# A change to a kernel

A Trainium2 kernel in raw Bass. Each change is traced through the code before it is run; then its result is given, and at the end why.

## The inputs

From the reference program:

~~~python
D_MODEL = 2048
BATCH = 1
SEQ = 256
DEPTH = 2
HEAD_DIM = 128
N_HEADS = D_MODEL // HEAD_DIM
A_Q_HEADS = N_HEADS // 2
A_KV_HEADS = A_Q_HEADS // 4
A_HALF_WINDOW = 128
B_HEADS = N_HEADS - A_Q_HEADS
B_CONFIGS = ((128, 1), (512, 4), (2048, 16))
C_HEADS = N_HEADS
GRID_W = 64
NA_KH = 8
NA_KW = 16
RMS_EPS = 1e-5
NEG = -1e30
A_Q_COLS = A_Q_HEADS * HEAD_DIM
A_KV_COLS = A_KV_HEADS * HEAD_DIM
B_COLS = B_HEADS * HEAD_DIM
AB_WIDTH = A_Q_COLS + B_COLS
AB_SPLITS = (A_Q_COLS,
             A_Q_COLS + A_KV_COLS,
             A_Q_COLS + 2 * A_KV_COLS,
             A_Q_COLS + 2 * A_KV_COLS + B_COLS,
             A_Q_COLS + 2 * A_KV_COLS + 2 * B_COLS,
             A_Q_COLS + 2 * A_KV_COLS + 3 * B_COLS)
AB_IN_COLS = A_Q_COLS + 2 * A_KV_COLS + 3 * B_COLS + AB_WIDTH
C_WIDTH = C_HEADS * HEAD_DIM
C_IN_COLS = 4 * C_WIDTH
DEPTH_2 = 1
POOL_WINDOWS = (2, 4, 8, 16)
POOL_GROUPS = 4
POOL_GROUP_DIM = D_MODEL // 16
GDN_HEAD_DIM = 128
GDN_CONV = 4
def setup_inputs(seed=0):
    out = dict(first_inputs(seed))
    for name, value in second_inputs(seed + 1).items():
        if name != "x":
            out[name + "_2"] = value
    return out
def setup_inputs(seed=0):
    import zlib
    import numpy as np
    out = dict(_drawn_inputs(seed))
    spreads = {}
    factors = {'ln_ab': 7.675,
     'sink_a': 4.877,
     'ln_c': 8.0,
     'rpb_c': 4.262,
     'norm1_w_2': 3.823,
     'pool_b_2': 64.0,
     'gdn_norm_w_2': 23.605,
     'lru_conv_b_2': 10.573,
     'lru_ba_2': 200.0,
     'lru_bx_2': 198.16,
     'norm2_w_2': 12.386,
     'final_norm_w_2': 22.687,
     'pool_scale_2': 7.782}
    for name, (base, spread) in spreads.items():
        noise = np.random.default_rng([zlib.crc32(name.encode()), seed]).standard_normal(out[name].shape)
        drawn = base * np.exp(spread * noise) if base else spread * noise
        out[name] = __import__('jax').numpy.asarray(drawn.astype(out[name].dtype))
    for name, factor in factors.items():
        out[name] = (out[name] * factor).astype(out[name].dtype)
    return out
~~~

## The kernel

This version passes the check below. Parts that the changes do not touch are left out, as marked.

~~~python
from contextlib import ExitStack
import concourse.bass as bass
from concourse import mybir
F32, FR = mybir.dt.float32, mybir.dt.float32r
ALU, ACT, AX_X = mybir.AluOpType, mybir.ActivationFunctionType, mybir.AxisListType.X
P = 128
S = 256
D = 2048
NT = S // P
NK = D // P
PANEL = 512
QK = 4
# ... lines 13 to 21 left out
POOL_G = 4
FFN_GROUPS = 3
N_AB, N_OUT, N_C, N_IN2, N_FFN = 13, 4, 16, 10, 12
AT_AB = 0
AT_OUT_AB = AT_AB + N_AB
AT_C = AT_OUT_AB + N_OUT
AT_OUT_C = AT_C + N_C
AT_IN2 = AT_OUT_C + N_OUT
AT_OUT2 = AT_IN2 + N_IN2
# ... lines 31 to 42 left out
U0, Q0, K0, V0, Z0, XR0, GR0, CONV0, SPARE0 = 0, 4, 10, 16, 22, 28, 34, 40, 58
SQ0 = CONV0 + 6
PR_LN_AB, PR_LN_C, PR_N1, PR_N2 = 0, 16, 32, 48
PR_LRU_CONV, PR_LRU_CB, PR_BA, PR_BX, PR_LAM, PR_PB, PR_PS, PR_GN = 64, 88, 94, 100, 106, 112, 116, 120
# ... lines 47 to 49 left out
PR_END = PR_FFN_CONV + 144
M_LEVEL, M_NAT, M_T, M_LE, M_GT, M_ONES, M_POOLW = 0, 7, 8, 9, 10, 11, 12
class Chain:
    def __init__(self, eng, sem):
        self.eng, self.sem, self.n = eng, sem, 0
    def then(self, ins):
        self.n = self.n + 1
        return ins.then_inc(self.sem, 1)
    def wait(self):
        self.eng.wait_ge(self.sem, self.n)
    def link(self, ins):
        self.then(ins)
        self.wait()
def program(nc, a):
    ctx = ExitStack()
    with ctx:
        def sb(name, shape, dt=F32):
            return ctx.enter_context(nc.sbuf_tensor(name, shape, dt))
        def sem(name):
            return ctx.enter_context(nc.semaphore(name))
        resid = sb("resid", [P, NT, D])
        act_hi = sb("act_hi", [P, NK, S], FR)
        act_lo = sb("act_lo", [P, NK, S], FR)
# ... lines 73 to 76 left out
        ident = sb("ident", [P, P])
        params = sb("params", [P, PR_END])
        sinks = sb("sinks", [P, HEADS])
        small = sb("small", [P, 256])
        gates = sb("gates", [P, 172])
        with nc.sbuf_tensor("proj", [P, 64, S], F32) as proj:
# ... lines 83 to 86 left out
        acc = ctx.enter_context(nc.psum_tensor("acc", [P, 2, 2 * PANEL], F32))
        aux = ctx.enter_context(nc.psum_tensor("aux", [P, 4, PANEL], F32))
        rpb_rows = a["rpb_rows"]
        x_landed = sem("x_landed")
        const_landed = sem("const_landed")
        raw_landed = [sem(f"raw_landed{c}") for c in range(4)]
        hi_ready, lo_ready, w_used = sem("hi_ready"), sem("lo_ready"), sem("w_used")
        evacuated = sem("evacuated")
        squares, squares_of_f, x_f_ready, resid_normed = (
            sem(n) for n in ("squares", "squares_of_f", "x_f_ready", "resid_normed"))
        var_ready, std_ready, norm_ready = sem("var_ready"), sem("std_ready"), sem("norm_ready")
        turned, hi_act, lo_act = sem("turned"), sem("hi_act"), sem("lo_act")
        params_turned, params_ready = sem("params_turned"), sem("params_ready")
        z_ready = sem("z_ready")
        staged, stage_open = sem("staged"), sem("stage_open")
        v_turned, v_ready = sem("v_turned"), sem("v_ready")
        scores_ready, biased, neg_max, probs_exp = sem("scores_ready"), sem("biased"), sem("neg_max"), sem("probs_exp")
        probs_ready, probs_turned, probs_out = sem("probs_ready"), sem("probs_turned"), sem("probs_out")
        o_ready, o_out, gated, y_hi, y_lo = (sem(n) for n in ("o_ready", "o_out", "gated", "y_hi", "y_lo"))
        bias_landed = [sem(f"bias_landed{b}") for b in range(2)]
        rpb_landed = [sem(f"rpb_landed{b}") for b in range(2)]
        rpb_spread, bias_masked, mask_landed = sem("rpb_spread"), sem("bias_masked"), sem("mask_landed")
        lnf_landed, mid_landed, gates_landed = sem("lnf_landed"), sem("mid_landed"), sem("gates_landed")
        act_chain, dve_chain, pool_chain = sem("act_chain"), sem("dve_chain"), sem("pool_chain")
        out_ready, stored = sem("out_ready"), sem("stored")
        conv_done, silu_done = sem("conv_done"), sem("silu_done")
        lru_pre, lru_sig, lru_ab, lru_m2, lru_mult, lru_gelu, lru_y = (
            sem(n) for n in ("lru_pre", "lru_sig", "lru_ab", "lru_m2", "lru_mult", "lru_gelu", "lru_y"))
        pool_d, pool_mm, pool_y = sem("pool_d"), sem("pool_mm"), sem("pool_y")
        gates_mm, gates_x, gates_exp, gates_w, gates_ln, gates_g, gates_cum, gates_ready = (
            sem(n) for n in ("gates_mm", "gates_x", "gates_exp", "gates_w", "gates_ln", "gates_g", "gates_cum",
                             "gates_ready"))
        sq_ready, ss_ready, ss_eps, ss_root, qk_ready = (
            sem(n) for n in ("sq_ready", "ss_ready", "ss_eps", "ss_root", "qk_ready"))
        gv_turned, gv_ready = sem("gv_turned"), sem("gv_ready")
        decay_in, decay_cum, decay_arg, decay_exp, gram_ready, gram_masked = (
            sem(n) for n in ("decay_in", "decay_cum", "decay_arg", "decay_exp", "gram_ready", "gram_masked"))
# ... lines 124 to 131 stand in the diff
        ff_conv, ff_gelu, ff_val, ff_split, final_landed = (
            sem(n) for n in ("ff_conv", "ff_gelu", "ff_val", "ff_split", "final_landed"))
        T = lambda b: work[:, 2 * b:2 * b + 2, :]
        E = lambda b: work[:, 4 + 2 * b:6 + 2 * b, :]
        PT = lambda b: work[:, 8 + 2 * b:10 + 2 * b, :]
        qs = lambda b: work[:, 12 + b, :]
# ... lines 138 to 142 left out
        ss, var, std, rstd = small[:, 0:2], small[:, 2:4], small[:, 4:6], small[:, 6:8]
        parts = gates[:, 156:164].rearrange("p (t i) -> p t i", t=NT)
        parts_f = gates[:, 164:172].rearrange("p (t i) -> p t i", t=NT)
        ss_f, two_var, two_std, two_rstd = small[:, 20:22], small[:, 8:12], small[:, 12:16], small[:, 16:20]
        mx = lambda b: small[:, 8 + 8 * b:10 + 8 * b]
        nm = lambda b: small[:, 10 + 8 * b:12 + 8 * b]
        rs = lambda b: small[:, 12 + 8 * b:14 + 8 * b]
        es = lambda b: small[:, 14 + 8 * b:16 + 8 * b]
        den = lambda b: small[:, 24 + 4 * b:26 + 4 * b]
        rden = lambda b: small[:, 26 + 4 * b:28 + 4 * b]
        lnf = proj[:, 48:56, :].rearrange("p a s -> p (a s)")
        final_gain = work[:, 16:24, :].rearrange("p a s -> p (a s)")
        by_token = lambda v: v.rearrange("p (t a) s -> p t (a s)", t=NT)
        xn = by_token(proj[:, 0:16, :])
        x_f, xn_f = xn, by_token(proj[:, 16:32, :])
        squared = by_token(work[:, 0:16, :])
        squared_f = lambda i: by_token(proj[:, 56 + 4 * (i % 2):60 + 4 * (i % 2), :])
        tiles = lambda first, n: proj[:, first:first + n, :]
        blocks = lambda first, n: proj[:, first:first + n // 2, :].rearrange("p a (b s) -> p (a b) s", b=2)
        wblocks = lambda first, n: work[:, first:first + n // 2, :].rearrange("p a (b s) -> p (a b) s", b=2)
        consts = wblocks(20, 16)
        const = lambda i: consts[:, i, :]
        lru_w = wblocks(6, 12)
        counts = work[:, 12:16, :]
        pool_a, pool_b = work[:, 16:20, :], work[:, 0:3, :]
        gate_w = small[:, 64:256]
        gw_hi, gw_lo = ff_hi[:, 0, 0:192], ff_hi[:, 1, 0:192]
# ... lines 170 to 175 stand in the diff
        g_x, g_u, g_w, g_eq, g_q, g_rc = (gates[:, 18 * i:18 * i + 18] for i in range(6))
        g_log, g_beta, g_cum, g_ncum = (by_tile(gates[:, 108 + 12 * i:120 + 12 * i]) for i in range(4))
        g_rest, g_nbeta = gates[:, 18:24], by_tile(gates[:, 36:48])
        bV = blocks(SPARE0, 12)
        gB, gX, gXT = blocks(Q0, 12), blocks(K0, 12), blocks(V0, 12)
        gU = blocks(CONV0 + 12, 12)
        gBm, gW1 = blocks(CONV0, 12), blocks(GR0, 12)
        gram = lambda h: wblocks(2 * h, 4)
        wspan = lambda h: work[:, 2 * h, :]
        norm_bank = lambda j: aux[:, 3, :] if j == 2 else acc[:, 1, j * PANEL:(j + 1) * PANEL]
# ... lines 186 to 189 left out
        def paired(eng, n, body, straight=1):
            for i in range(straight):
                body(i, i % 2)
            pairs = (n - straight) // 2
            if pairs:
                with eng.Fori(0, pairs) as r:
                    body(2 * r + straight, 1)
                    body(2 * r + (straight + 1), 0)
            if n % 2 == 0:
                body(n - 1, 1)
        @block.sync
        def _(sp):
            def load(first, gp, rows, cols):
                for c in range(4):
                    if not first:
                        sp.wait_ge(lo_ready, 4 * gp - 3 + c)
                    src = rows(c)[:, cols].rearrange("(k p) n -> p k n", p=P)
                    sp.dma_start(raw[:, c, :, :], src).then_inc(raw_landed[c], 16)
# ... lines 208 to 212 left out
            sp.dma_start(ident[:], a["ident"]).then_inc(const_landed, 16)
            for i in range(3):
                rows = a[f"rows{i}"]
                sp.dma_start(work[0:rows.shape[0], i, 0:P], rows).then_inc(const_landed, 16)
            sp.dma_start(sinks[:, 0:A_HEADS], row_of(a["sink_a"], A_HEADS)).then_inc(const_landed, 16)
            for t in range(NT):
                sp.dma_start(resid[:, t, :], a["x"][t * P:(t + 1) * P, :]).then_inc(x_landed, 16)
            for p, (col, _) in enumerate(AB_PANELS):
                load(p == 0, p, rows_of(a["w_in_ab"]), slice(col, col + PANEL))
            panels(a["w_out_ab"], AT_OUT_AB, N_OUT)
            with sp.Fori(0, HEADS // 4) as j:
                for kind in range(3):
                    load(False, 3 * j + (AT_C + kind), rows_of(a["w_in_c"]), bass.ds(j * PANEL + kind * D, PANEL))
            panels(a["w_in_c"], AT_C + 12, 4, col0=3 * D)
            panels(a["w_out_c"], AT_OUT_C, N_OUT)
            for p, panel in enumerate(IN2_PANELS):
                col = panel * PANEL + (12 if panel >= 7 else 0)
                load(False, AT_IN2 + p, rows_of(a["w_in_2"]), slice(col, col + PANEL))
            panels(a["w_out_2"], AT_OUT2, N_OUT)
            up, down = a["ffn_up_2"], a["ffn_down_2"]
            with sp.Fori(0, FFN_GROUPS) as g:
                gp = g * N_FFN + AT_FFN
                for half in range(2):
                    with sp.Fori(0, 4) as q:
                        load(False, gp + q + 4 * half, rows_of(up),
                             bass.ds(g * D + q * PANEL + half * FFN_GROUPS * D, PANEL))
# ... lines 239 to 248 stand in the diff
            copy = lambda out, in_, **k: nc.scalar.activation(out, in_, ACT.Copy, **k)
            def split(gp, c, first=False):
                act.wait_ge(raw_landed[c], 16 * gp + 16)
                if not first:
                    act.wait_ge(w_used, 4 * gp + c - 1)
                copy(w_hi[:, c % 2], raw[:, c]).then_inc(hi_ready, 1)
            def prime(gp):
                for c in range(2):
                    split(gp, c, first=isinstance(gp, int) and gp == 0)
            def panel(gp, between=None, after=None, summed=True, last=False):
                for c in range(4):
                    if c < 2:
                        split(gp, c + 2)
                    elif not last:
                        split(gp + 1, c - 2)
                    if between:
                        between(c)
                if after:
                    if summed:
                        act.wait_ge(w_used, 4 * gp + 4)
                    after()
            def gemm(gp0, n, after_panel=None, summed=True):
                after = lambda i, parity: (lambda: after_panel(i, parity)) if after_panel else None
                paired(act, n, lambda i, parity: panel(gp0 + i, after=after(i, parity), summed=summed))
# ... lines 273 to 291 left out
            def root(k):
                act.wait_ge(var_ready, k + 1)
                out, in_ = (two_std, two_var) if k == 2 else (std, var)
                nc.scalar.activation(out, in_, ACT.Sqrt).then_inc(std_ready, 1)
            def sum_into(k, gp0, last=False):
                for i in range(N_OUT):
                    def between(c):
                        if c == 1 and i > 0:
                            act.wait_ge(evacuated, gp0 + i)
# ... lines 301 to 304 left out
                act.wait_ge(evacuated, gp0 + N_OUT)
# ... lines 306 to 351 left out
            def attend(layer, n):
                def between(c):
# ... lines 354 to 362 left out
            def high(layer, j):
                act.wait_ge(gated, 4 * layer + j + 1)
                copy(ff_hi[:, 4 * j:4 * j + 4, :], proj[:, 4 * j:4 * j + 4, :]).then_inc(y_hi, 1)
            def finish(layer, gp, parity):
                def between(c):
# ... lines 368 to 393 left out
            def mixers(p, c):
# ... lines 395 to 411 left out
                if 0 <= b < LRU_B:
# ... lines 413 to 415 left out
                    f(proj[:, CONV0 + 6 + b, :], pre[:, S:2 * S], ACT.Sigmoid,
                      bias=params[:, PR_BX + b:PR_BX + b + 1]).then_inc(lru_sig, 1)
# ... lines 418 to 427 left out
                if (p, c) == (5, 0):
                    act.wait_ge(lru_m2, 1)
                    f(tiles(XR0, LRU_B), tiles(XR0, LRU_B), ACT.Sqrt).then_inc(lru_mult, 1)
                if (p, c) == (5, 1):
                    act.wait_ge(evacuated, AT_IN2 + 4)
                    f(tiles(GR0, LRU_B), tiles(GR0, LRU_B), ACT.Gelu_apprx_tanh).then_inc(lru_gelu, 1)
                if p >= 6 and c == 0:
# ... lines 435 to 437 left out
                    f(q, q, ACT.Silu).then_inc(silu_done, 1)
                    if x < 3:
                        act.wait_ge(silu_done, x + 1)
# ... lines 441 to 443 left out
                if 6 <= p < 9 and c == 2:
                    act.wait_ge(ss_eps, p - 5)
                    f(inv_norm(p - 6), inv_norm(p - 6), ACT.Sqrt).then_inc(ss_root, 1)
# ... lines 447 to 456 left out
            def middle():
# ... lines 458 to 460 left out
                copy(act_hi[:, 0:POOL_G, :], tiles(U0, POOL_G))
                copy(act_hi[:, POOL_G + GDN_H:NK, :], tiles(XR0, LRU_B)).then_inc(mid_hi, 1)
                act.wait_ge(conv_done, LRU_B + 18)
                f(tiles(CONV0 + 16, 2), tiles(CONV0 + 16, 2), ACT.Silu).then_inc(silu_done, 1)
                f(tiles(Z0, GDN_H), tiles(Z0, GDN_H), ACT.Silu).then_inc(silu_done, 1)
                with act.Fori(0, 6) as r:
                    for g in range(3):
                        act.wait_ge(w1_ready, 3 * r + g + 1)
                        copy(gW1[:, 4 * g:4 * g + 4, :], aux[:, g, :].rearrange("p (a b) -> p a b", a=4)
                             ).then_inc(w1_out, 1)
                for j in range(3):
# ... lines 472 to 480 stand in the diff
            def ffn():
                def gate_out(gp, i, parity):
                    copy(work[:, bass.ds(4 * i, 4), :], acc[:, parity, :].rearrange("p (j s) -> p j s", j=4)
                         ).then_inc(evacuated, 1)
                def gelu(g, i):
# ... lines 486 to 488 left out
                def group(g, last=False):
                    gp = g * N_FFN + AT_FFN
                    gemm(gp, 4, lambda i, parity: gate_out(gp, i, parity))
                    gemm(gp + 4, 4, lambda i, parity: gelu(g, i), summed=False)
                    if last:
                        sum_into(4, gp + 8, last=True)
                        root(4)
                    else:
                        gemm(gp + 8, 4)
                with act.Fori(0, FFN_GROUPS - 1) as g:
# ... lines 499 to 501 left out
            copy(params[:, 0:PR_END], aux[:, 0, 0:PR_END]).then_inc(params_ready, 1)
# ... lines 503 to 528 left out
            act.dma_start(lnf, row_of(a["ln_f"], D)).then_inc(lnf_landed, 16)
# ... lines 530 to 534 left out
            for p, panel_ in enumerate(IN2_PANELS):
# ... lines 536 to 539 left out
                panel(AT_IN2 + p, lambda c: mixers(p, c), out)
            act.wait_ge(evacuated, AT_OUT2)
            middle()
            sum_into(3, AT_OUT2)
            root(3)
            norm_out(3, PR_N2)
            act.dma_start(final_gain, row_of(a["final_norm_w_2"], D)).then_inc(final_landed, 16)
            ffn()
        @block.vector
        def _(dve):
            chain = Chain(dve, dve_chain)
            tt = nc.vector.tensor_tensor
            ts = nc.vector.tensor_scalar
            stt = nc.vector.scalar_tensor_tensor
            def split(gp, c):
                dve.wait_ge(hi_ready, 4 * gp + c + 1)
                tt(w_lo[:, c % 2], raw[:, c], w_hi[:, c % 2].bitcast(F32), ALU.subtract).then_inc(lo_ready, 1)
# ... lines 557 to 577 stand in the diff
            def inverse_rms(k, eps):
                dve.wait_ge(squares, 4 * k + 4)
                chain.link(nc.vector.tensor_reduce(ss, parts, AX_X, ALU.add))
                ts(var, ss, 1.0 / D, eps, ALU.mult, ALU.add).then_inc(var_ready, 1)
                dve.wait_ge(std_ready, k + 1)
                chain.link(nc.vector.reciprocal(rstd, std))
            def sum_and_gain(i, parity):
                add_resid(i, parity)
                if isinstance(i, int) and i == 0:
                    dve.wait_ge(lnf_landed, 16)
                dve.wait_ge(evacuated, AT_OUT_C + i + 1)
                cols = bass.ds(i * PANEL, PANEL)
                tt(x_f[:, :, cols], resid[:, :, cols], lnf[:, cols].unsqueeze(1).broadcast_to([P, NT, PANEL]),
                   ALU.mult).then_inc(x_f_ready, 1)
            def two_norms(k):
                dve.wait_ge(squares, 4 * k + 4)
                dve.wait_ge(squares_of_f, 4)
                nc.vector.tensor_reduce(ss_f, parts_f, AX_X, ALU.add)
                chain.link(nc.vector.tensor_reduce(ss, parts, AX_X, ALU.add))
                chain.link(ts(two_var[:, 0:2], ss, 1.0 / D, 1e-5, ALU.mult, ALU.add))
                chain.link(ts(var, two_var[:, 0:2], 1e-6, None, ALU.mult))
                stt(two_var[:, 2:4], ss_f, 1.0 / D, var, ALU.mult, ALU.add).then_inc(var_ready, 1)
                dve.wait_ge(std_ready, k + 1)
                chain.link(nc.vector.reciprocal(two_rstd, two_std))
                for t in range(NT):
                    ins = ts(xn_f[:, t, :], x_f[:, t, :], two_rstd[:, 2 + t:3 + t], None, ALU.mult)
                ins.then_inc(norm_ready, 1)
            def norm(k, eps):
                inverse_rms(k, eps)
                for t in range(NT):
                    ins = ts(xn[:, t, :], resid[:, t, :], rstd[:, t:t + 1], None, ALU.mult)
# ... lines 609 to 614 stand in the diff
                        ins = stt(act_lo[:, kb, :], aux[:, q % 4, j * S:(j + 1) * S],
                                  params[:, gain + kb:gain + kb + 1], act_hi[:, kb, :].bitcast(F32),
                                  ALU.mult, ALU.subtract)
                    ins.then_inc(lo_act, 1)
# ... lines 619 to 626 stand in the diff
                    dve.wait_ge(o_ready, HEADS * layer + n - 1)
                nc.vector.tensor_copy(Vn(b), aux[:, 2, 0:S].rearrange("p (k d) -> p k d", k=NT)).then_inc(v_ready, 1)
            def bias_and_max(layer, n, b):
                n0 = HEADS * layer
                dve.wait_ge(scores_ready, n0 + n + 1)
                if layer == 0:
# ... lines 633 to 637 left out
                stt(T(b), aux[:, b, :].rearrange("p (t s) -> p t s", t=NT), SCALE, bias(b),
                    ALU.mult, ALU.add).then_inc(biased, 1)
                dve.wait_ge(biased, n0 + n + 1)
                chain.link(nc.vector.tensor_reduce(mx(b), T(b), AX_X, ALU.max))
                if layer == 0:
                    ins = ts(nm(b), mx(b), sinks[:, bass.ds(n, 1)], -1.0, ALU.max, ALU.mult)
# ... lines 644 to 656 left out
            def out_out(layer, n):
                dve.wait_ge(o_ready, HEADS * layer + n + 1)
                nc.vector.tensor_copy(proj[:, n, :], aux[:, 2, S:2 * S]).then_inc(o_out, 1)
            def attend(layer, n):
                def between(c):
# ... lines 662 to 670 left out
            def gate(layer, j):
# ... lines 672 to 675 left out
                tt(y, y, proj[:, Z_TILE + 4 * j:Z_TILE + 4 * j + 4, :], ALU.mult).then_inc(gated, 1)
            def low(layer, j):
                dve.wait_ge(y_hi, 4 * layer + j + 1)
                tt(ff_lo[:, 4 * j:4 * j + 4, :], proj[:, 4 * j:4 * j + 4, :], ff_hi[:, 4 * j:4 * j + 4, :].bitcast(F32),
                   ALU.subtract).then_inc(y_lo, 1)
            def finish(layer, gp):
                def between(c):
# ... lines 683 to 711 left out
            def conv_lru(b):
                conv_rows([proj[:, SPARE0 + b, :]], [proj[:, XR0 + b, :]],
                          [lambda j: params[:, PR_LRU_CONV + 6 * j + b:PR_LRU_CONV + 6 * j + b + 1]],
                          [params[:, PR_LRU_CB + b:PR_LRU_CB + b + 1]], 4).then_inc(conv_done, 1)
# ... lines 716 to 719 left out
            def mixers(p, c):
# ... lines 721 to 728 left out
                if (p, c) == (0, 1):
                    dve.wait_ge(gw_high, 1)
                    tt(gw_lo, gate_w, gw_hi.bitcast(F32), ALU.subtract).then_inc(gw_low, 1)
                if (p, c) == (1, 1):
# ... lines 733 to 738 left out
                    ts(g_u, g_eq, -1.0, None, ALU.mult).then_inc(gates_x, 1)
                if (p, c) == (1, 2):
# ... lines 741 to 743 left out
                    stt(g_rc, g_w, -1.0, g_eq, ALU.add, ALU.add).then_inc(gates_w, 1)
# ... lines 745 to 758 left out
                if (p, c) == (2, 1):
# ... lines 760 to 763 left out
                    ts(g_nbeta, g_beta, -1.0, None, ALU.mult).then_inc(gates_ready, 1)
# ... lines 765 to 772 left out
                if (p, c) == (4, 2):
                    dve.wait_ge(lru_ab, 1)
                    chain.link(tt(m2, lru_a, lru_a, ALU.mult))
                    stt(m2, m2, 1.0, work[:, 0:LRU_B, :], ALU.add, ALU.mult).then_inc(lru_m2, 1)
# ... lines 777 to 787 left out
                if (p, c) == (5, 3):
                    dve.wait_ge(lru_gelu, 1)
                    tt(m2, xc, gr, ALU.mult).then_inc(lru_y, 1)
# ... lines 791 to 799 left out
                if p >= 7 and c == 1:
# ... lines 801 to 803 left out
                    tt(q, q, aux[:, 2:4, :].rearrange("p a (b s) -> p (a b) s", b=2), ALU.mult).then_inc(qk_ready, 1)
# ... lines 805 to 813 left out
                if 6 <= p < 9 and c == 2:
                    x = p - 6
                    dve.wait_ge(ss_ready, x + 1)
                    ts(inv_norm(x), aux[:, 1, 8 * x:8 * x + 8], 1e-6, None, ALU.add).then_inc(ss_eps, 1)
                if 6 <= p < 9 and c == 3:
# ... lines 819 to 826 left out
                    tt(diag.rearrange("p a (b s) -> p (a b) s", b=2), ident[:].unsqueeze(1).broadcast_to([P, 8, P]),
                       inv_norm(x).unsqueeze(2).broadcast_to([P, 8, P]), ALU.mult).then_inc(diag_ready, 1)
                if 20 <= at < 38:
                    conv_qkv(at - 20)
            def middle():
# ... lines 832 to 841 left out
                four = lambda v, g: v[:, 4 * g:4 * g + 4, :]
# ... lines 843 to 847 left out
                for g in range(3):
                    dve.wait_ge(x_turned, g + 1)
                    nc.vector.tensor_copy(four(gXT, g), bank4(aux[:, g, :])).then_inc(x_next, 1)
# ... lines 851 to 857 left out
                def better(r, last=False):
                    for g in range(3):
                        dve.wait_ge(z_ready_inv, 3 * r + g + 1)
                        if not last:
                            tt(four(gX, g), four(gX, g), bank4(acc_bank(g)), ALU.subtract)
                        tt(four(gXT, g), four(gXT, g), bank4(aux[:, g, :]), ALU.subtract).then_inc(x_next, 1)
                with dve.Fori(0, 5) as r:
                    better(r)
                better(5, last=True)
# ... lines 867 to 869 left out
                nc.vector.tensor_copy(heads(gU, 0), six(0)).then_inc(u_out, 1)
                dve.wait_ge(carry_mm, 1)
                for h in range(GDN_H):
                    ins = stt(bV[:, 2 * h + 1, :], six(1)[:, h, :], g_nbeta[:, 1, h:h + 1], bV[:, 2 * h + 1, :],
                              ALU.mult, ALU.add)
# ... lines 875 to 897 stand in the diff
            def ffn():
                def conv_gate(gp, g, base, i):
                    dve.wait_ge(evacuated, gp + i + 1)
                    chain.n = base + 8 * g + 2 * i
                    conv_rows([ff_gate[:, 4 * i + j, :] for j in range(4)], [work[:, 4 * i + j, :] for j in range(4)],
                              [lambda tap, j=j: params[:, bass.ds(PR_FFN_CONV + 48 * tap + 16 * g + 4 * i + j, 1)]
                               for j in range(4)], [None] * 4, 3).then_inc(ff_conv, 1)
                def val_out(g, i, parity):
                    dve.wait_ge(ff_gelu, 4 * g + i + 1)
                    gate = ff_gate[:, bass.ds(4 * i, 4), :]
                    chain_ins = tt(gate, gate, acc[:, parity, :].rearrange("p (j s) -> p j s", j=4), ALU.mult)
                    chain_ins.then_inc(evacuated, 1)
                base = chain.n
                def group(g, last=False):
                    gp = g * N_FFN + AT_FFN
                    gemm(gp, 4, lambda i, parity: conv_gate(gp, g, base, i), summed=False)
                    gemm(gp + 4, 4, lambda i, parity: val_out(g, i, parity))
                    gemm(gp + 8, 3, add_resid)
                    panel(gp + 11, after=lambda: add_resid(3, 1), last=last)
                with dve.Fori(0, FFN_GROUPS - 1) as g:
                    group(g)
                group(FFN_GROUPS - 1, last=True)
                chain.n = base + 8 * FFN_GROUPS
# ... lines 921 to 933 stand in the diff
                panel(AT_C + p)
            for r in range(2):
# ... lines 936 to 954 stand in the diff
            copy = nc.gpsimd.tensor_copy
            def stage(layer, n, b, needs, q, k, v):
                pool.wait_ge(evacuated, needs)
                if not (isinstance(n, int) and n < 2 and layer == 0):
                    pool.wait_ge(scores_ready, HEADS * layer + n - 1)
                pool.sem_inc(stage_open, 1)
                for out, tile in ((vs(b), v), (qs(b), q), (ks(b), k)):
                    ins = copy(out, proj[:, tile, :])
                ins.then_inc(staged, 1)
            def mask(n, b):
                pool.wait_ge(rpb_landed[b], 64 * (n // 2 + 1) if isinstance(n, int) else n * 32 + (64 - 32 * b))
                nc.gpsimd.tensor_tensor(bias(b), bias(b), cmask, ALU.add).then_inc(bias_masked, 1)
# ... lines 967 to 970 left out
            with pool.Fori(0, HEADS // 4) as j:
# ... lines 972 to 977 left out
            add, mul, sub = ALU.add, ALU.mult, ALU.subtract
            tt = nc.gpsimd.tensor_tensor
# ... lines 980 to 1012 left out
            with pool.Fori(0, FFN_GROUPS) as g:
                with pool.Fori(0, 4) as i:
                    pool.wait_ge(evacuated, g * N_FFN + i + (AT_FFN + 5))
                    y = ff_gate[:, bass.ds(4 * i, 4), :]
                    hi, lo = ff_hi[:, bass.ds(4 * i, 4), :], ff_lo[:, bass.ds(4 * i, 4), :]
                    copy(hi, y).then_inc(ff_val, 1)
                    pool.wait_ge(ff_val, 4 * g + i + 1)
                    tt(lo, y, hi.bitcast(F32), sub).then_inc(ff_split, 1)
        @block.tensor
        def _(pe):
            mm = nc.tensor.matmul
            def panel(gp, parity, hi, lo, between=None, ready=None):
                if not (isinstance(gp, int) and gp < 2):
                    pe.wait_ge(evacuated, gp - 1)
                out = lambda j: acc[:, parity, j * S:(j + 1) * S]
                for c in range(4):
                    if ready:
                        ready(c)
                    pe.wait_ge(hi_ready, 4 * gp + c + 1)
                    for j in range(4):
                        for k in range(QK):
                            w = w_hi[:, c % 2, k, j * P:(j + 1) * P]
                            mm(out(j), w, hi[:, 4 * c + k, :], start=(c == 0 and k == 0 and j % 2 == 0),
                               stop=False, skip_group_check=True)
                            mm(out(j), w, lo[:, 4 * c + k, :], start=False, stop=False, skip_group_check=True)
                    pe.wait_ge(lo_ready, 4 * gp + c + 1)
                    for j in range(4):
                        for k in range(QK):
                            ins = mm(out(j), w_lo[:, c % 2, k, j * P:(j + 1) * P], hi[:, 4 * c + k, :],
                                     start=False, stop=(c == 3 and k == QK - 1), skip_group_check=True)
                    ins.then_inc(w_used, 1)
                    if between:
                        between(c)
            def project(gp0, n, hi, lo, ready=None):
                paired(pe, n, lambda i, parity: panel(gp0 + i, parity, hi, lo,
                                                      ready=ready if isinstance(i, int) and i == 0 else None))
            def deproject(gp0, n, hi, lo, ready=None):
                def step(i, parity):
                    gp = gp0 + i
                    first = isinstance(i, int) and i == 0
                    pe.wait_ge(evacuated, gp if gp0 is AT_OUT_AB and first else gp - 1)
                    out = lambda t: acc[:, parity, t * PANEL:(t + 1) * PANEL]
                    for c in range(4):
                        if first and ready:
                            ready(c)
                        pe.wait_ge(hi_ready, 4 * gp + c + 1)
                        pe.wait_ge(lo_ready, 4 * gp + c + 1)
                        for k in range(QK):
                            for t in range(NT):
                                x_hi = hi[:, 4 * c + k, t * P:(t + 1) * P]
                                x_lo = lo[:, 4 * c + k, t * P:(t + 1) * P]
                                mm(out(t), x_hi, w_hi[:, c % 2, k, :], start=(c == 0 and k == 0), stop=False)
                                mm(out(t), x_hi, w_lo[:, c % 2, k, :], start=False, stop=False)
                                ins = mm(out(t), x_lo, w_hi[:, c % 2, k, :], start=False,
                                         stop=(c == 3 and k == QK - 1))
                        ins.then_inc(w_used, 1)
# ... lines 1069 to 1075 stand in the diff
                        for t in range(NT):
                            kb = 2 * q + j
# ... lines 1078 to 1085 stand in the diff
                early = lambda m: isinstance(n, int) and n < m and layer == 0
                if not early(1):
                    pe.wait_ge(v_ready, n0 + n)
                if not early(3):
                    pe.wait_ge(o_out, n0 + n - 2)
                for k in range(NT):
                    ins = nc.tensor.transpose(aux[:, 2, k * P:(k + 1) * P], vs(b)[:, k * P:(k + 1) * P], ident[:])
                ins.then_inc(v_turned, 1)
                if not early(2):
                    pe.wait_ge(biased, n0 + n - 1)
                for t in range(NT):
                    ins = mm(aux[:, b, t * S:(t + 1) * S], qs(b)[:, t * P:(t + 1) * P], ks(b),
# ... lines 1098 to 1118 left out
            def attend(layer, n):
                def between(c):
# ... lines 1121 to 1128 left out
            def finish(layer):
                def between(c):
# ... lines 1131 to 1221 left out
            def middle():
                pe.wait_ge(qk_ready, 3)
                pe.wait_ge(decay_exp, 3)
                for h in range(GDN_H):
# ... lines 1226 to 1234 left out
                    mm(high[:, S + P:2 * S], k[:, 0:P], k[:, P:S], start=True, stop=True).then_inc(gram_ready, 1)
# ... lines 1236 to 1242 left out
                pe.wait_ge(silu_done, 5)
                pe.wait_ge(evacuated, AT_OUT2)
# ... lines 1245 to 1271 left out
                for h in range(GDN_H):
                    ins = mm(acc[:, 0, h * P:(h + 1) * P], gXT[:, 2 * h, :], bV[:, 2 * h, :], start=True, stop=True)
                ins.then_inc(u_mm, 1)
                pe.wait_ge(u_out, 1)
                for h in range(GDN_H):
                    ins = mm(acc[:, 1, h * P:(h + 1) * P], gram(h)[:, 3, :], gU[:, h, :], start=True, stop=True)
                ins.then_inc(carry_mm, 1)
                pe.wait_ge(rhs_ready, 1)
                for h in range(GDN_H):
                    ins = mm(acc[:, 0, h * P:(h + 1) * P], gXT[:, 2 * h + 1, :], bV[:, 2 * h + 1, :],
# ... lines 1282 to 1284 left out
                for h in range(GDN_H):
                    out = aux[:, h // 2, (h % 2) * S:(h % 2 + 1) * S]
                    mm(out, gU[:, h, :], wspan(h), start=True, stop=False)
                    ins = mm(out[:, P:S], gU[:, GDN_H + h, :], gram(h)[:, 2, :], start=False, stop=True)
                    if h % 2 == 1:
# ... lines 1290 to 1296 stand in the diff
                n = a[f"rows{i}"].shape[0]
                nc.tensor.transpose(aux[:, 0, at:at + n], work[0:n, i, 0:P], ident[0:n, 0:n]
                                    ).then_inc(params_turned, 1)
                at += n
            pe.wait_ge(params_ready, 1)
            turn_norm(0)
            attention_layer(0)
            deproject(AT_OUT_AB, N_OUT, ff_hi, ff_lo, lambda c: pe.wait_ge(y_lo, c + 1))
            turn_norm(1)
            attention_layer(1)
            deproject(AT_OUT_C, N_OUT, ff_hi, ff_lo, lambda c: pe.wait_ge(y_lo, 4 + c + 1))
# ... lines 1308 to 1314 stand in the diff
                    pe.wait_ge(mid_split, 1)
                else:
# ... lines 1317 to 1327 stand in the diff
    dist = np.abs(t[:, None] - t[None, :]).astype(np.float32)
    slopes = np.exp2(-8.0 * np.arange(1, HEADS + 1, dtype=np.float32) / HEADS).astype(np.float32)
    band = np.where(dist <= 128, 0.0, NEG)
    count = sum(((t[:, None] - t[None, :]) % d == 0) & (dist <= w // 2) for w, d in ((128, 1), (512, 4), (2048, 16)))
    held = np.where(count > 0, np.log(np.maximum(count, 1)), NEG)
# ... lines 1333 to 1351 left out
def lay_out(x):
    import numpy as np
    rows = lambda *names: np.concatenate([np.reshape(x[n], (-1, P)) for n in names])
# ... lines 1355 to 1381 left out
~~~

## The check

Each version is built for the chip and then run in the instruction-level simulator with its race detector on. The run must end, and the outputs must be finite and agree with the reference within bounds. A version can fail by a data race, a semaphore race, a deadlock, NaN or inf, wrong values, a read of memory that it has not written, or a refusal by the build. The simulator fills memory that was never written with NaN and refuses most reads of bytes that still belong to an earlier tile. The race detector takes semaphore waits and drains, with what follows from them, as order. Queue order serves between TensorE's matmuls and transposes, except in the row-tile case below; on another engine it does not order a compute instruction's write after an earlier compute instruction's read, whatever the distance. It also counts as data races, when nothing orders them, two engines on one PSUM bank and 32-partition quadrant, reads included; two matmuls from different row tiles of one tiling mode into one bank and quadrant; and two Pool instructions in which different Q7 cores both read or both write the same 16 partitions, the cores being counted from each operand's start partition. A wait on an engine's compute instruction covers its earlier compute instructions. Most reads of SBUF or PSUM bytes last written under another tensor's name are refused, padding included.

## Change 1, to the kernel above

~~~diff
--- before.py
+++ after.py
@@ -124,8 +124,8 @@
         level_open, level_masked, x_init, x_turned, x_next, w1_ready, w1_out, z_ready_inv = (
             sem(n) for n in ("level_open", "level_masked", "x_init", "x_turned", "x_next", "w1_ready", "w1_out", "z_ready_inv"))
         u_mm, u_out, carry_mm, rhs_ready = sem("u_mm"), sem("u_out"), sem("carry_mm"), sem("rhs_ready")
-        go_ready, go_sq, go_ss, go_eps, go_root, go_y = (
-            sem(n) for n in ("go_ready", "go_sq", "go_ss", "go_eps", "go_root", "go_y"))
+        go_ready, go_sq, go_ss, go_eps, go_root, go_diag, go_inv, go_y = (
+            sem(n) for n in ("go_ready", "go_sq", "go_ss", "go_eps", "go_root", "go_diag", "go_inv", "go_y"))
         mid_hi, mid_split, gdn_split = sem("mid_hi"), sem("mid_split"), sem("gdn_split")
         gw_high, gw_low, gates_out, gates_turned, diag_ready, inv_ready = (
             sem(n) for n in ("gw_high", "gw_low", "gates_out", "gates_turned", "diag_ready", "inv_ready"))
@@ -170,6 +170,7 @@
         gates_t = work[0:12, 5, :]
         diag = work[:, 16:20, :]
         inv_norm = lambda x: small[:, 8 + 8 * x:16 + 8 * x]
+        go_norm = small[:, 8:20]
         decay_rows = lambda h: wblocks(26 + h % 2, 2)
         a_log, dt_bias, exp_a_log, c_neg, c_pos = (small[:, 32 + 6 * i:38 + 6 * i] for i in range(5))
         by_tile = lambda v: v.rearrange("p (t h) -> p t h", t=NT)
@@ -239,10 +240,11 @@
                 with sp.Fori(0, 4) as q:
                     load(False, gp + q + 8, lambda c: down[bass.ds(g * D + c * 512, 512), :],
                          bass.ds(q * PANEL, PANEL))
-            for t in range(NT):
-                sp.wait_ge(out_ready, t + 1)
-                sp.dma_start(a["out"][t * P:(t + 1) * P, :], resid[:, t, :]).then_inc(stored, 16)
-            sp.wait_ge(stored, 16 * NT)
+            for i in range(2 * NT):
+                t, half = i // 2, slice(i % 2 * D // 2, (i % 2 + 1) * D // 2)
+                sp.wait_ge(out_ready, i + 1)
+                sp.dma_start(a["out"][t * P:(t + 1) * P, half], resid[:, t, half]).then_inc(stored, 16)
+            sp.wait_ge(stored, 16 * 2 * NT)
         @block.scalar
         def _(act):
             chain = Chain(act, act_chain)
@@ -472,9 +474,8 @@
                     act.wait_ge(go_ready, j + 1)
                     f(tiles(SQ0 + 2 * j, 2), aux[:, j, :].rearrange("p (a s) -> p a s", a=2), ACT.Square
                       ).then_inc(go_sq, 1)
-                for j in range(3):
-                    act.wait_ge(go_eps, j + 1)
-                    f(tiles(GR0 + 2 * j, 2), tiles(GR0 + 2 * j, 2), ACT.Sqrt).then_inc(go_root, 1)
+                act.wait_ge(go_eps, 1)
+                f(go_norm, go_norm, ACT.Sqrt).then_inc(go_root, 1)
                 for j in range(3):
                     act.wait_ge(go_y, j + 1)
                     copy(act_hi[:, POOL_G + 2 * j:POOL_G + 2 * j + 2, :], tiles(K0 + 2 * j, 2)).then_inc(mid_hi, 1)
@@ -557,21 +558,24 @@
             def prime(gp):
                 for c in range(2):
                     split(gp, c)
-            def panel(gp, between=None, after=None, summed=True, last=False):
+            def panel(gp, between=None, after=None, summed=True, last=False, early=False):
                 for c in range(4):
+                    if c == 3 and early:
+                        dve.wait_ge(w_used, 4 * gp + 4)
+                        after()
                     if c < 2:
                         split(gp, c + 2)
                     elif not last:
                         split(gp + 1, c - 2)
                     if between:
                         between(c)
-                if after:
+                if after and not early:
                     if summed:
                         dve.wait_ge(w_used, 4 * gp + 4)
                     after()
-            def gemm(gp0, n, after_panel=None, summed=True):
+            def gemm(gp0, n, after_panel=None, summed=True, early=False):
                 after = lambda i, parity: (lambda: after_panel(i, parity)) if after_panel else None
-                paired(dve, n, lambda i, parity: panel(gp0 + i, after=after(i, parity), summed=summed))
+                paired(dve, n, lambda i, parity: panel(gp0 + i, after=after(i, parity), summed=summed, early=early))
             def add_resid(i, parity):
                 cols = resid[:, :, bass.ds(i * PANEL, PANEL)]
                 tt(cols, cols, acc[:, parity, :].rearrange("p (t n) -> p t n", t=NT), ALU.add).then_inc(evacuated, 1)
@@ -609,6 +613,8 @@
                 ins.then_inc(norm_ready, 1)
             def norm_low(k, gain):
                 for q in range(8):
+                    if k == 0 and q == 4:
+                        prime(0)
                     dve.wait_ge(hi_act, 8 * k + q + 1)
                     for j in range(2):
                         kb = 2 * q + j
@@ -619,8 +625,9 @@
             def norm_resid(k, eps, gain):
                 inverse_rms(k, eps)
                 for t in range(NT):
-                    ins = stt(resid[:, t, :], resid[:, t, :], rstd[:, t:t + 1], gain, ALU.mult, ALU.mult)
-                    yield ins
+                    for half in (slice(0, D // 2), slice(D // 2, D)):
+                        stt(resid[:, t, half], resid[:, t, half], rstd[:, t:t + 1], gain[:, half], ALU.mult, ALU.mult
+                            ).then_inc(out_ready, 1)
             def v_out(layer, n, b):
                 dve.wait_ge(v_turned, HEADS * layer + n + 1)
                 if not (isinstance(n, int) and n < 2 and layer == 0):
@@ -875,23 +882,26 @@
                 ins.then_inc(rhs_ready, 1)
                 dve.wait_ge(u_mm, 2)
                 nc.vector.tensor_copy(heads(gU, 1), six(0)).then_inc(u_out, 1)
+                dve.wait_ge(silu_done, 6)
+                y = lambda j: tiles(K0 + 2 * j, 2)
                 for j in range(3):
-                    dve.wait_ge(go_ss, j + 1)
-                    ts(tiles(GR0 + 2 * j, 2), norm_bank(j).rearrange("p (a s) -> p a s", a=2), 1.0 / P, 1e-6,
-                       ALU.mult, ALU.add).then_inc(go_eps, 1)
-                dve.wait_ge(silu_done, 6)
+                    dve.wait_ge(go_ready, j + 1)
+                    chain.link(stt(y(j), aux[:, j, :].rearrange("p (a s) -> p a s", a=2), params[:, PR_GN:PR_GN + 1],
+                                   tiles(Z0 + 2 * j, 2), ALU.mult, ALU.mult))
+                dve.wait_ge(go_ss, 1)
+                ts(go_norm, aux[:, 3, 0:12], 1.0 / P, 1e-6, ALU.mult, ALU.add).then_inc(go_eps, 1)
+                dve.wait_ge(go_root, 1)
+                chain.link(nc.vector.reciprocal(go_norm, go_norm))
+                for j in range(3):
+                    tt(four(gW1, j), ident[:].unsqueeze(1).broadcast_to([P, 4, P]),
+                       go_norm[:, 4 * j:4 * j + 4].unsqueeze(2).broadcast_to([P, 4, P]), ALU.mult).then_inc(go_diag, 1)
                 def low_part(j):
                     dve.wait_ge(mid_hi, j + 2)
                     hi = act_hi[:, POOL_G + 2 * j:POOL_G + 2 * j + 2, :].bitcast(F32)
-                    tt(act_lo[:, POOL_G + 2 * j:POOL_G + 2 * j + 2, :], tiles(K0 + 2 * j, 2), hi, ALU.subtract
-                       ).then_inc(gdn_split, 1)
+                    tt(act_lo[:, POOL_G + 2 * j:POOL_G + 2 * j + 2, :], y(j), hi, ALU.subtract).then_inc(gdn_split, 1)
                 for j in range(3):
-                    dve.wait_ge(go_root, j + 1)
-                    rn, y = tiles(GR0 + 2 * j, 2), tiles(K0 + 2 * j, 2)
-                    chain.link(nc.vector.reciprocal(rn, rn))
-                    chain.link(stt(y, aux[:, j, :].rearrange("p (a s) -> p a s", a=2), params[:, PR_GN:PR_GN + 1], rn,
-                                   ALU.mult, ALU.mult))
-                    tt(y, y, tiles(Z0 + 2 * j, 2), ALU.mult).then_inc(go_y, 1)
+                    dve.wait_ge(go_inv, j + 1)
+                    tt(y(j), y(j), norm_bank(j).rearrange("p (a s) -> p a s", a=2), ALU.mult).then_inc(go_y, 1)
                     if j > 0:
                         low_part(j - 1)
                 low_part(2)
@@ -921,13 +931,12 @@
             chain.link(nc.vector.memset(sinks[:, A_HEADS:HEADS], NEG))
             dve.wait_ge(const_landed, 16 * 5)
             norm(0, 1e-5)
-            prime(0)
             dve.wait_ge(params_ready, 1)
             norm_low(0, PR_LN_AB)
             for p in range(N_AB - 1):
                 panel(AT_AB + p, attend(0, AB_FIRST_HEAD[p]) if p in AB_FIRST_HEAD else None)
             finish(0, AT_AB + N_AB - 1)
-            gemm(AT_OUT_AB, N_OUT, add_resid)
+            gemm(AT_OUT_AB, N_OUT, add_resid, early=True)
             norm(1, 1e-5)
             norm_low(1, PR_LN_C)
             for p in range(3):
@@ -936,19 +945,18 @@
                 for i, (_, _, head) in enumerate(C_SIX):
                     panel(6 * r + (AT_C + 3 + i), None if head is None else attend(1, 8 * r + head))
             finish(1, AT_C + N_C - 1)
-            gemm(AT_OUT_C, N_OUT, sum_and_gain)
+            gemm(AT_OUT_C, N_OUT, sum_and_gain, early=True)
             two_norms(2)
             norm_low(2, PR_N1)
             for p in range(N_IN2):
                 panel(AT_IN2 + p, lambda c: mixers(p, c))
             middle()
-            gemm(AT_OUT2, N_OUT, add_resid)
+            gemm(AT_OUT2, N_OUT, add_resid, early=True)
             norm(3, 1e-6)
             norm_low(3, PR_N2)
             ffn()
             dve.wait_ge(final_landed, 16)
-            for ins in norm_resid(4, 1e-6, final_gain):
-                ins.then_inc(out_ready, 1)
+            norm_resid(4, 1e-6, final_gain)
         @block.gpsimd
         def _(pool):
             chain = Chain(pool, pool_chain)
@@ -1069,7 +1077,9 @@
                 paired(pe, n, step)
             def turn_norm(k, rows=xn):
                 pe.wait_ge(norm_ready, k + 1)
-                for q in range(8):
+                turn(k, rows, 0, 4)
+            def turn(k, rows, first, end):
+                for q in range(first, end):
                     if q >= 4:
                         pe.wait_ge(lo_act, 8 * k + q - 3)
                     for j in range(2):
@@ -1078,8 +1088,14 @@
                             ins = nc.tensor.transpose(aux[:, q % 4, j * S + t * P:j * S + (t + 1) * P],
                                                       rows[:, t, kb * P:(kb + 1) * P], ident[:])
                     ins.then_inc(turned, 1)
-            def normed(k):
-                return lambda c: pe.wait_ge(lo_act, 8 * k + 2 * c + 2)
+            def normed(k, rows=xn):
+                def ready(c):
+                    if c == 1:
+                        turn(k, rows, 4, 6)
+                    if c == 2:
+                        turn(k, rows, 6, 8)
+                    pe.wait_ge(lo_act, 8 * k + 2 * c + 2)
+                return ready
             def turn_v_and_scores(layer, n, b):
                 n0 = HEADS * layer
                 pe.wait_ge(staged, n0 + n + 1)
@@ -1290,7 +1306,14 @@
                         ins.then_inc(go_ready, 1)
                 for j in range(3):
                     pe.wait_ge(go_sq, j + 1)
-                    mm(norm_bank(j), const(M_ONES), tiles(SQ0 + 2 * j, 2), start=True, stop=True).then_inc(go_ss, 1)
+                    for i in range(4):
+                        ins = mm(aux[:, 3, 4 * j + i:4 * j + i + 1],
+                                 proj[:, SQ0 + 2 * j + i // 2, (i % 2) * P:(i % 2 + 1) * P],
+                                 const(M_ONES)[:, 0:1], start=True, stop=True)
+                ins.then_inc(go_ss, 1)
+                for j in range(3):
+                    pe.wait_ge(go_diag, j + 1)
+                    mm(norm_bank(j), const(M_ONES), tiles(GR0 + 2 * j, 2), start=True, stop=True).then_inc(go_inv, 1)
             pe.wait_ge(const_landed, 16 * 5)
             at = 0
             for i in range(3):
@@ -1308,7 +1331,7 @@
             turn_norm(2, xn_f)
             for p in range(N_IN2):
                 panel(AT_IN2 + p, p % 2, act_hi, act_lo, lambda c: mixers(p, c),
-                      ready=normed(2) if p == 0 else None)
+                      ready=normed(2, xn_f) if p == 0 else None)
             middle()
             def mixed(c):
                 if c == 0:
@@ -1317,11 +1340,14 @@
                     pe.wait_ge(gdn_split, min(c + 1, 3))
             deproject(AT_OUT2, N_OUT, act_hi, act_lo, mixed)
             turn_norm(3)
-            with pe.Fori(0, FFN_GROUPS) as g:
+            def group(g, ready=None):
                 gp = g * N_FFN + AT_FFN
-                project(gp, 4, act_hi, act_lo, normed(3))
+                project(gp, 4, act_hi, act_lo, ready)
                 project(gp + 4, 4, act_hi, act_lo)
                 deproject(gp + 8, 4, ff_hi, ff_lo, lambda c: pe.wait_ge(ff_split, 4 * g + c + 1))
+            group(0, normed(3))
+            with pe.Fori(1, FFN_GROUPS) as g:
+                group(g)
 def shape_constants():
     import numpy as np
     t = np.arange(S)
~~~

### Trace

1. Hunks in order.
   - Semaphores `go_diag`, `go_inv` and the view `go_norm = small[:, 8:20]` are added.
   - SP's output store becomes four half-row DMAs, and `stored` is awaited at 64.
   - ACT does one `Sqrt` over `go_norm` instead of three over GR0 tiles.
   - DVE `panel`/`gemm` gain `early`, which runs `after()` before the c == 3 split.
   - `prime(0)` moves into `norm_low(0)` at q == 4.
   - `norm_resid` becomes a plain function with two halves per t.
   - DVE's tail of `middle` is rewritten: `y(j)` is formed from `aux[:, j, :]` after `go_ready`, then come `go_norm`, diagonals in `gW1`, and a multiply by `norm_bank(j)`.
   - Three calls pass `early=True`.
   - PE `turn_norm` stops at q = 4, and `normed` issues turns 4..7 inside the first panel.
   - PE's tail of `middle` makes twelve one-column sums in `aux[:, 3, 0:12]`, then three broadcasts.
   - PE's FFN group 0 is peeled.

2. Output store. `i` = 0..3 gives t = 0,0,1,1, and `i % 2 * D // 2` gives column 0 or 1024. DVE's t-outer, half-inner order makes `out_ready` 1..4 match those pieces. `norm_resid` no longer contains `yield`, so the direct call executes it. Four increments of 16 make 64 = `16 * 2 * NT`. Closed.

3. Can `early` deadlock? For panel gp, DVE at c = 0, 1 performs splits (gp,2) and (gp,3), so `lo_ready` reaches 4gp+4. At c = 2 it waits for ACT's hi of (gp+1,0), which needs `w_used` 4gp+3. At c = 3 it waits for `w_used` 4gp+4, for which PE needs `lo_ready` and `hi_ready` 4gp+4, and in a projection's first panel also `y_lo` or `gdn_split` from DVE's work before the `gemm`, all already provided. ACT's `sum_into` waits on `evacuated` gp0+i at c == 1 of the following panel, and that increment now comes earlier than before. In the last trip, i = 3, the same counts hold. `sum_and_gain` also waits only on its own `evacuated` and on `lnf_landed`. No cycle appears.

4. Can the split turns deadlock? For k = 0, PE turns q = 0..3, then c = 0 waits `lo_act` 2, `hi_ready` 1 and `lo_ready` 1. DVE finishes q = 0..3 and primes before waiting for `hi_act` 5, so `lo_ready` 1 and 2 can arrive, provided ACT primes before its later turns; that ACT line is left out. At c = 1 PE turns q = 4, 5 after `lo_act` 1, 2 and waits `lo_act` 4. At c = 2 it turns q = 6, 7 after `lo_act` 3, 4 and waits 6; c = 3 waits 8. For k = 1..3, DVE's last panel of the previous projection already gives two lo chunks. For k = 2 the row source is passed as `xn_f` in both places. Bank reuse is still guarded by `lo_act` at 8k+q-3. Whether a left-out PE `between` of the first panel touches `aux` cannot be seen. The printed counts close.

5. FFN peeling. The first panel's `ready` for groups 1 and 2 had only satisfied waits on `lo_act`; now it is None there, so the turns happen once. `pe.Fori(1, FFN_GROUPS)` runs g = 1, 2. Consistent.

6. Do the new sums compute the right number? `aux[:, 3, 4j+i]` contracts head dimension of a 128-token block of squares against a ones column, so each partition holds one token's sum. Block i is tile i//2, half i%2, which agrees with `blocks(GR0, 12)` used by `four(gW1, j)`. The diagonal times ones in `norm_bank(j)` spreads the reciprocal across partitions per token. Then y = o·gain·z·rn, algebraically the old product. Every sum is a single start/stop matmul; the Trainium skill's PSUM page says `first_mm` clears bits and not data, so earlier columns survive.

7. Buffer reuse. `go_norm` overlaps `inv_norm` columns, but the latter's readers precede `diag_ready`, long before PE's `go_ss`. GR0 was last read as `gW1` by PE during the inverse rounds. K0 as `gX` is last used there too; the output matmuls use `gU`, `wspan` and `gram`. `norm_bank(2)` = `aux[:, 3, :]` is overwritten only after `go_diag` 3, which follows DVE's read of `aux[:, 3, 0:12]`. Those places close.

8. Who reads `aux[:, j, :]`, and when? ACT does `act.wait_ge(go_ready, j + 1)` and then `f(tiles(SQ0 + 2 * j, 2), aux[:, j, :]..., ACT.Square).then_inc(go_sq, 1)`. DVE does `dve.wait_ge(go_ready, j + 1)` and then `stt(y(j), aux[:, j, :]..., ...)`. Both are released by the same increment, on the same bank and all four quadrants. For j = 0, PE's `go_ready` 1 after heads 0 and 1 frees both.

9. Does something else order them? DVE's extra wait, `silu_done` 6, is met by the `f(tiles(Z0, GDN_H), ...)` activation, which ACT issues before its w1 loop and therefore before the Squares. `chain.link` waits only on DVE's own work. The first DVE wait depending on `go_sq` is `go_ss`, standing after all three `stt`s. On ACT, the first wait on DVE after the Squares is `go_eps` 1, also later. In the old code DVE read `aux[:, j, :]` after `go_root`, a chain running through `go_eps`, `go_ss` and `go_sq`; that order went with the removed `wait_ge(go_root, j + 1)`. For j = 1 and 2 the pattern repeats.

10. Do two reads matter? The Trainium skill's PSUM page states that ScalarE and VectorE on one bank and quadrant at once collide, reads against reads included, and colliding reads return wrong data. The check counts such a pair as a data race when nothing orders it.

11. Weighing: the unordered pair of step 9 stands on printed lines and holds in every schedule, since the detector works from order rather than timing. The other hunks close as far as printed. The forecast is a reported PSUM bank conflict between ACT's Square and DVE's `stt` on `aux` bank 0, in the tail of `middle`.

Verdict before the run: it fails with a data race (chance of passing: 4 in 100).

### Result

The version failed with a data race.

~~~text
PsumBankConflict: PSUM bank conflict (core 0): Activation READ(aux) and the earlier DVE READ(aux) both use PSUM bank 4, partitions 0-31, and nothing orders them: the earlier instruction is DVE instruction #828 and engine Activation is only synchronized with DVE instructions through #827.
Prior Instruction I-4251 : DVE TensorScalarPtr wait:S[go_ready]>=1 out=[dt.float32@proj_set+2560:[[16384, 128], [1, 512]]] in=[dt.float32@aux_set:[[2048, 128], [1, 512]], dt.float32@params_set+120:[[337, 128], [1, 1]], dt.float32@proj_set+5632:[[16384, 128], [1, 512]]] op0=AluOpType.mult reverse0=False op1=AluOpType.mult reverse1=False apply_transpose=False is_tensor_scalar_addr=False is_scalar_tensor_tensor=True is_tensor_tensor_scan=False negate_second_output=False  update:S[dve_chain]++1
Current Instruction I-1967 : ACT Activation wait:S[go_ready]>=1 out=[dt.float32@proj_set+11776:[[16384, 128], [1, 512]]] in=[dt.float32@aux_set:[[2048, 128], [1, 512]], 0, 1, 0] func=ActivationFunctionType.Square  update:S[go_sq]++1
~~~

## Trying a fix

Step 8 found this pair: I-4251 is the `stt` forming `y(0)`, I-1967 the `Square` of the same `aux` bank, both waiting only on `go_ready` 1. A repair needs an edge between the two readers; `go_sq`, already counted per j, supplies it for all three banks.

~~~diff
--- before.py
+++ after.py
@@ -886,5 +886,5 @@
                 y = lambda j: tiles(K0 + 2 * j, 2)
                 for j in range(3):
-                    dve.wait_ge(go_ready, j + 1)
+                    dve.wait_ge(go_sq, j + 1)
                     chain.link(stt(y(j), aux[:, j, :].rearrange("p (a s) -> p a s", a=2), params[:, PR_GN:PR_GN + 1],
                                    tiles(Z0 + 2 * j, 2), ALU.mult, ALU.mult))
~~~

`go_sq` j + 1 follows ACT's own `go_ready` wait, so the DVE read still comes after PE's write and now after the `Square` too. No cycle arises: ACT's next wait on DVE, `go_eps`, stands after all three Squares, and PE's sums need only `go_sq`. No count changes. The remaining risk is a second fault behind this one, such as the late turns in `normed` meeting a left-out `between` that uses `aux`. Chance of passing: 86 in 100.

The patched version passed the check.

The run confirms that waiting on `go_sq` j + 1 orders all three pairs; it was not run on a chip. The patch cures the fault, keeps the rest of the change and gives up only the overlap of each `stt` with the `Square` of its bank, which the rule forbids. "Waiting only on `go_ready` 1" is too narrow: DVE has also passed `silu_done` 6, which does not order the Squares. The forecast's left-out `between` was a guess, and no hunk was tested alone.

## Why change 1 failed

The check's text gives the rule: two engines on one PSUM bank and quadrant need an order, reads included. In the kernel before the change, all three `dve.wait_ge(go_ss, j + 1)` stood before the DVE `stt`s that read `aux[:, j, :]` in this tail, and PE raised `go_ss` after waiting for `go_sq`.

On a chip, by the Trainium skill's PSUM page, overlapping reads raise an error and mostly return wrong data; one increment frees both readers, so overlap is likely.

The trace in hindsight. The forecast of the trace was right. Step 8 decided it, by setting the two `go_ready` waits side by side, and step 9 showed that no other wait orders the reads.

Step 9 misleads in one place: "that order went with the removed `wait_ge(go_root, j + 1)`". The old code's three `dve.wait_ge(go_ss, j + 1)` already stood before the `aux` reads and were enough. The order was lost when the reads moved ahead of the single `go_ss` wait.

These counts of steps 2 to 4 agree with the printed code: 64 for `stored`, `w_used` 4gp+3 and 4gp+4, `lo_act` 2, 4, 6, 8.

Step 4 (ACT's priming, PE's `between`) and step 7 (last reads of GR0 and K0) rested on left-out lines. The patched version keeps every other hunk and passed, so the check raised no objection to them together.

To carry over. When a change moves a PSUM access or replaces a wait before it, check whether another engine reads or writes the same bank and 32-partition quadrant, and whether some remaining wait still orders the two accesses, even if both are reads.
